# A change to a kernel

A Trainium2 kernel in Tile. Each change is traced through the code before it is run; then its result is given, and at the end why.

## The inputs

From the reference program:

~~~python
D_MODEL = 2048
BATCH = 1
SEQ = 256
DEPTH = 1
MIX_WIDTH = D_MODEL
ATTN_WIDTH = MIX_WIDTH // 2
CONV_WIDTH = MIX_WIDTH - ATTN_WIDTH
HEAD_DIM = 128
N_HEADS = ATTN_WIDTH // HEAD_DIM
CONV_GROUP = 128
N_CONV_GROUPS = CONV_WIDTH // CONV_GROUP
CONV_K = 3
IN_WIDTH = 3 * ATTN_WIDTH + 3 * CONV_WIDTH
MOBA_BLOCK = 256
MOBA_TOPK = 3
Q_CHUNK = 32
D_FF = 5632
FFN_CONV_K = 3
EPS = 1e-6
NEG_INF = -1e30
kernel_name = "hybrid_moba_shortconv_convffn_block"
_drawn_inputs = setup_inputs
def setup_inputs(seed: int = 0) -> dict:
    key = jax.random.key(seed)
    ks = jax.random.split(key, 20)
    f32 = jnp.float32
    nrm = lambda k, shape, s: jax.random.normal(k, shape, f32) * s
    gain = lambda k, shape: 1.0 + 0.02 * jax.random.normal(k, shape, f32)
    return {
        "x": jax.random.normal(ks[0], (BATCH, SEQ, D_MODEL), f32),
        "c": jax.random.normal(ks[1], (BATCH, D_MODEL), f32),
        "w_ada": nrm(ks[2], (DEPTH, D_MODEL, 6 * D_MODEL), 0.5 * D_MODEL ** -0.5),
        "b_ada": nrm(ks[3], (DEPTH, 6 * D_MODEL), 0.02),
        "norm1_g": gain(ks[4], (DEPTH, D_MODEL)),
        "w_in": nrm(ks[5], (DEPTH, D_MODEL, IN_WIDTH), D_MODEL ** -0.5),
        "q_norm_g": gain(ks[6], (DEPTH, HEAD_DIM)),
        "k_norm_g": gain(ks[7], (DEPTH, HEAD_DIM)),
        "conv_w": nrm(ks[8], (DEPTH, CONV_K, CONV_WIDTH), CONV_K ** -0.5),
        "conv_b": nrm(ks[9], (DEPTH, CONV_WIDTH), 0.02),
        "attn_out_g": gain(ks[10], (DEPTH, ATTN_WIDTH)),
        "conv_out_g": gain(ks[11], (DEPTH, CONV_WIDTH)),
        "w_out": nrm(ks[12], (DEPTH, MIX_WIDTH, D_MODEL), MIX_WIDTH ** -0.5),
        "norm2_g": gain(ks[13], (DEPTH, D_MODEL)),
        "w_ffn_up": nrm(ks[14], (DEPTH, D_MODEL, 2 * D_FF), D_MODEL ** -0.5),
        "ffn_conv_w": nrm(ks[15], (DEPTH, FFN_CONV_K, 2 * D_FF), FFN_CONV_K ** -0.5),
        "ffn_conv_b": nrm(ks[16], (DEPTH, 2 * D_FF), 0.02),
        "w_ffn_down": nrm(ks[17], (DEPTH, D_FF, D_MODEL), D_FF ** -0.5),
    }
def setup_inputs(seed=0):
    import zlib
    import numpy as np
    out = dict(_drawn_inputs(seed))
    spreads = {}
    factors = {'norm1_g': 7.366,
     'q_norm_g': 8.0,
     'k_norm_g': 8.0,
     'conv_b': 8.0,
     'attn_out_g': 8.0,
     'conv_out_g': 8.0,
     'norm2_g': 8.0,
     'ffn_conv_b': 8.0}
    for name, (base, spread) in spreads.items():
        noise = np.random.default_rng([zlib.crc32(name.encode()), seed]).standard_normal(out[name].shape)
        drawn = base * np.exp(spread * noise) if base else spread * noise
        out[name] = __import__('jax').numpy.asarray(drawn.astype(out[name].dtype))
    for name, factor in factors.items():
        out[name] = (out[name] * factor).astype(out[name].dtype)
    return out
~~~

## The kernel

This version passes the check below. Parts that the changes do not touch are left out, as marked.

~~~python
from contextlib import ExitStack
import concourse.bass as bass
import concourse.tile as tile
from concourse import mybir
from concourse.masks import make_identity
from concourse._compat import with_exitstack
F32 = mybir.dt.float32
F32R = mybir.dt.float32r
AF = mybir.ActivationFunctionType
ALU = mybir.AluOpType
AX = mybir.AxisListType
P = 128
D = 2048
S = 256
NK = D // P
ATT = 1024
HD = 128
NH = 8
DFF = 5632
EPS = 1e-6
SCALE = HD ** -0.5
NEG = -1e30
SH1, SC1, G1, SH2, SC2, G2 = range(6)
CFG = {'plan': [['a', 0, 6], ['b', 0, 6], ['u', 6, 7], ['d', [[1, 's'], [0, 's'], [3, 's'], [2, 'AB'], [4, 's']]],
          ['u', 7, 11], ['d', [[6, 's'], [5, 'AB'], [8, 's'], [7, 'AB'], [9, 'AB']]], ['u', 11, 17],
          ['d', [[11, 's'], [10, 'AB'], [13, 's'], [12, 'AB'], [15, 's'], [14, 'AB']]], ['u', 17, 22]],
 'last': 16,
 'gate_rows': [30, 32, 34, 36, 38, 40, 46, 48, 50, 52, 54, 56, 58, 60, 62, 64],
 'unit_act': [0, 1, 2, 3, 4, 5, 6, 7],
 'join': [[-17, -14], [-10, -6]],
 'ada': [[2, 0, 2048, False, 26, 22], [5, 0, 2048, False, 40, 32],
         [0, 8, 512, True, 11, 12], [3, 8, 512, False, 55, 7], [4, 0, 1024, False, 23, 22], [0, 4, 512, True, 4, 6],
         [0, 12, 512, False, 17, 4], [1, 4, 512, False, 4, 6], [4, 12, 512, False, 67, 8], [1, 8, 1024, False, 9, 8],
         [4, 8, 512, False, 64, 8], [3, 0, 1024, False, 46, 10]],
 'bufs': [38, 6, 6, 3, 5],
 'early': [[0, 8], [0, 4], [1, 8], [1, 4]],
 'early_ada': [[1, 0, 128, True], [0, 0, 128, True], [1, 1, 128, True], [0, 1, 128, True], [1, 2, 256, True],
               [0, 2, 256, True]],
 'early_loads': [('a0.0', 0, 8), ('a0.0', 8, 16), ('a1.0', 0, 8), ('a1.0', 8, 16), ('w0', 0, 1), ('w0', 1, 2),
 ('w0', 2, 4), ('w1', 0, 2), ('a2.0', 0, 8), ('a2.0', 8, 16), ('a3.0', 0, 8), ('a3.0', 8, 16),
 ('w1', 2, 4), ('w2', 0, 4), ('w3', 0, 4), ('a4.0', 0, 8), ('a4.1', 0, 8), ('w4', 0, 4),
 ('a5.0', 0, 8), ('a5.1', 0, 8), ('w5', 0, 4)],
 'early_seq': ['raw 1', 'ada 0 0 0 8', 'ada 0 0 8 16', 'adev 0', 'cols 0', 'raw 2 3', 'x0', 'ada 1 0 0 8', 'rT',
 'x1', 'hf 0', 'tr 6 7', 'norm 4', 'hv 0 0 1', 'ada 1 0 8 16', 'adev 1', 'cols 1', 'hh 0', 'hl 0',
 'hi 0 1 2', 'lo 0 0 1', 'mm c0 0 01', 'mm c1 0 01', 'lo 0 1 2', 'mm c0 0 2', 'mm c1 0 2', 'norm 5',
 'hi 0 2 4', 'lo 0 2 4', 'mm x0 0', 'norm 6 7', 'hi 1 0 2', 'lo 1 0 2', 'ev c0', 'mm x1 0', 'ev c1',
 'mm v0 0', 'ada 2 0 0 16', 'adev 2', 'cols 2', 'hf 1', 'ev x0', 'ada 3 0 0 8', 'mm v1 0',
 'ada 3 0 8 16', 'adev 3', 'cols 3', 'hh 1', 'hl 1', 'hi 2 0 4', 'lo 2 0 4', 'mm x1 1', 'hi 3 0 4',
 'lo 3 0 4', 'ev x1', 'mm v0 1', 'mm v1 1', 'ev v0', 'norm 1 2 3', 'mm c0 1', 'hi 1 2 4',
 'lo 1 2 4', 'ev v1', 'mm c1 1', 'ev c0', 'ada 4 0 0 8', 'mm x0 1', 'ev c1', 'ada 4 1 0 8',
 'adev 4', 'cols 4', 'split 4', 'ev x0', 'mm g0 0', 'mm g0 1', 'ada 5 0 0 8', 'mm g1 0',
 'ada 5 1 0 8', 'adev 5', 'cols 5', 'ch 2 3', 'ev g0', 'mm g1 1', 'split 5', 'ev g1'],
 'turns': [['q', 0, 2], ['q', 2, 4], ['c', 2, 4], ['k', 0, 4],
           ['g', 2, 4], ['x', 2, 4], ['x', 4, 8], ['v', 2, 4], ['g1', 4, 8], ['k1', 4, 8], ['v0', 4, 8], ['c', 4, 8],
           ['g0', 4, 8], ['v1', 4, 8], ['q1', 4, 8], ['q0', 4, 16], ['k0', 4, 8], ['k0', 8, 16], ['v0', 8, 16],
           ['q1', 8, 12], ['q1', 12, 16], ['k1', 8, 16], ['v1', 8, 16], ['c0', 8, 16], ['x0', 8, 16], ['g0', 8, 16],
           ['x1', 8, 16], ['c1', 8, 16], ['g1', 8, 16]],
 'fill': [[3, 12]],
 'fill_at': [0, 14, 11],
 'tr3': 0,
 'keep': {},
 'taps': [1, 0, 0],
 'sslag': 1,
 'split': 8,
 'heads': [2, 8, 8, 4, 5, 5, 4, 4],
 'head_steps': [1, 1, 2, 3, 5],
 'conv': [[1, 3, 3, 3, 5, 8, 8, 8], [1, 2, 3, 2, 2, 3, 5, 5]],
 'qk': [[3, 5], [3, 7]],
 'norms': [52, 55],
 'x1': 47,
 'fcols': 14,
 'vload': 17,
 'slag': [[1, 3], [4, 9]],
 'hold': [1, 1, 0],
 'evac': [1, 1, 1],
 'sq': [5, 8, 2],
 'tr': [4, 7, 3],
 'part': 2,
 'up': [0, 1, 3],
 'gate': [-10, -9, -2, -1],
 'cls': {'add': 2,
         'h2_rest': 1,
         'att_n': 1,
         'qk_norm': 0,
         'out_norm': 0,
         'cols': -1,
         'conv_q': 0,
         'att_q': -1,
         'up_gate': 2,
         'hold_a': 2,
         'spread': 1,
# ... lines 92 to 145 left out
):
    nc = tc.nc
    mm = nc.tensor.matmul
    act = nc.scalar.activation
    V = nc.vector
    const = ctx.enter_context(tc.tile_pool(name="const", bufs=1))
    sb = ctx.enter_context(tc.tile_pool(name="sb", bufs=1))
    ps = ctx.enter_context(tc.tile_pool(name="ps", bufs=1, space=bass.MemoryType.PSUM))
    ctx.enter_context(tc.manual_schedule())
    def bank(name):
        return ps.tile([P, 512], F32, tag="b", bufs=8, name=name)
    N_T2K, N_T1K, N_RAW, N_HL, N_T4K = CFG["bufs"]
    def t2k(name, dt=F32):
        return sb.tile([P, 512], dt, tag="t2k", bufs=N_T2K, name=name)
    def t1k(name, dt=F32):
        return sb.tile([P, 256], dt, tag="t1k", bufs=N_T1K, name=name)
    def small(n, name):
        return sb.tile([P, n], F32, tag="small", bufs=16, name=name, padded_shape=[P, 32])
    def t4k(name, dt=F32):
        return sb.tile([P, 1024], dt, tag="t4k", bufs=N_T4K, name=name)
    def rows(t, srcs, queue):
        at = 0
        for src, r in srcs:
            queue.dma_start(t[at:at + r, :], src)
            at += r
    def by_p(v):
        return v.rearrange("(r p) -> r p", p=P)
# ... lines 173 to 176 left out
    ident = const.tile([P, P], F32, name="ident")
    make_identity(nc, ident)
    ones = const.tile([P, P], F32, name="ones")
    nc.vector.memset(ones, 1.0)
    onesr = const.tile([P, P], F32R, name="onesr")
    V.tensor_copy(onesr, ones)
    mask = const.tile([P, P], F32, name="mask")
# ... lines 184 to 186 left out
    maskb, identb = (const.tile([P, P], mybir.dt.bfloat16, name=n) for n in ("maskb", "identb"))
# ... lines 188 to 190 left out
    def to_cols(v, n, name):
        p = bank("pv_" + name)
        nc.tensor.transpose(p[:, :n], v[:n, :], ident[:n, :n])
        t = const.tile([P, n], F32, name=name)
        act(t, p[:, :n], AF.Copy)
        return t
    def rsqrt_a(ss, n, scale):
        m, t = small(n, "rsm"), small(n, "rst")
        V.tensor_scalar(m, ss, scale, EPS, op0=ALU.mult, op1=ALU.add)
        act(t, m, AF.Sqrt)
        return m, t
    def rsqrt_b(r, m, t):
        V.reciprocal(out=r, in_=t)
        V.scalar_tensor_tensor(out=t, in0=r, scalar=-0.5, in1=r, op0=ALU.mult, op1=ALU.mult)
        V.tensor_tensor(out=t, in0=t, in1=m, op=ALU.mult)
        V.scalar_tensor_tensor(out=r, in0=t, scalar=1.5, in1=r, op0=ALU.add, op1=ALU.mult)
    def rsqrt(r, ss, n, scale):
        rsqrt_b(r, *rsqrt_a(ss, n, scale))
    pending, ready = [], []
    def want(issue):
        pending.append(issue)
    etiles = {}
    def load_next():
        while pending and isinstance(pending[0], tuple) and pending[0][0] in etiles:
            key, issue = pending.pop(0)
            issue(etiles[key])
        if not pending:
            return
        e = pending.pop(0)
        if e is None:
            return
        if isinstance(e, Ada):
            e.home()
            return
        t = sb.tile([P, 4, 512], F32, tag="raw", bufs=N_RAW, name="raw")
        if isinstance(e, tuple):
            etiles[e[0]] = t
            e[1](t)
        else:
            e(t)
            ready.append(t)
    def take():
        t = ready.pop(0)
        return t
    def w_load(w, k0, nk, cols):
        def issue(t):
            if len(cols) == 1:
                a, n = cols[0]
                nc.sync.dma_start(
                    t[:, :nk, :n], w[0, k0 * P:(k0 + nk) * P, a:a + n].rearrange("(k p) f -> p k f", p=P))
            else:
                at = 0
                for a, n in cols:
                    nc.sync.dma_start(
                        t[:, :nk, at:at + n],
                        w[0, k0 * P:(k0 + nk) * P, a:a + n].rearrange("(k p) f -> p k f", p=P))
                    at += n
        return issue
    splits, halfway = [], []
    held = []
    def split_hi(nk, gate=None):
        t = held.pop(0) if nk == "B" else take()
        n = {"A": 3, "B": 4}.get(nk, nk)
        if gate is not None:
            w = t[:, :nk]
            V.tensor_tensor(out=w, in0=w, in1=gB[gate].unsqueeze(1).to_broadcast([P, nk, 512]), op=ALU.mult)
        hi = sb.tile([P, 4, 512], F32R, tag="hi", bufs=N_HL, name="hi")
        act(hi[:, :n], t[:, :n], AF.Copy)
        if nk == "A":
            b = sb.tile([P, 4, 512], F32, tag="raw", bufs=N_RAW, name="sums")
# ... lines 261 to 265 left out
    def split_lo():
        t, hi, half = halfway.pop(0)
        nk = {"A": 3, "B": 4}.get(half, half)
        lo = sb.tile([P, 4, 512], F32R, tag="lo", bufs=N_HL, name="lo")
        V.tensor_tensor(out=lo[:, :nk], in0=t[:, :nk], in1=hi[:, :nk].bitcast(F32), op=ALU.subtract)
        splits.append((hi, lo))
        load_next()
    csil = const.tile([P, NK], F32, name="csil")
    crep = const.tile([P, NK, 32], F32, name="crep")
    A1 = const.tile([P, NK], F32, name="A1")
    B1 = const.tile([P, NK], F32, name="B1")
    A2 = const.tile([P, NK], F32, name="A2")
    B2 = const.tile([P, NK], F32, name="B2")
    class Ada:
        def __init__(self, part, c0, n, pe):
            self.part, self.c0, self.n, self.pe = part, c0, n, pe
            self.rows = 2048 // n
            self.tiles = NK // self.rows
            self.nch = n // P
            self.acc = None
            self.two = []
        def want(self, r, i=0, n=0):
            a = self.part * D + self.c0 * P
            k0 = r * self.rows
            n = n or self.rows
            def issue(t):
                nc.sync.dma_start(self.view(t)[:, i:n], w_ada[0, (k0 + i) * P:(k0 + n) * P, a:a + self.n]
                                  .rearrange("(k p) f -> p k f", p=P))
            return issue
        def home(self):
            what = f"ada{self.part}_{self.c0}"
            self.acc = sb.tile([P, 4, 512], F32, tag="raw", bufs=N_RAW, name=what).rearrange("p a b -> p (a b)")
            nc.gpsimd.memset(self.acc, 0.0)
            a = self.part * D + self.c0 * P
            nc.gpsimd.dma_start(self.acc[0:1, :], b_ada[0:1, a:a + self.n])
        def view(self, t):
            return t.rearrange("p a b -> p (a b)").rearrange("p (k f) -> p k f", f=self.n)
        def consume(self, r, t=None, js=None):
            t = self.view(take() if t is None else t)
            if r == 0 and self.acc is None:
                what = f"ada{self.part}_{self.c0}"
                self.acc = (bank(what) if self.pe else t4k(what) if self.n > 512 else t2k(what))[:, :self.n]
            for j in js or range(self.rows):
                i = self.rows * r + j
# ... lines 310 to 321 left out
        def gate(self):
            return self.part in (G1, G2)
        def evac(self):
            if self.pe:
                ev = t2k(f"adae{self.part}_{self.c0}")[:, :self.n]
                act(ev, self.acc, AF.Copy)
                self.acc = ev
        def sum_rows(self):
            p = bank(f"adab{self.part}")
            for j in range(4):
                q = slice(32 * j, 32 * j + 32)
                mm(p[q, :], ones[:, :32], self.acc[:, 512 * j:512 * j + 512], start=True, stop=True,
                   tile_position=(0, 32 * j))
            r = t2k(f"adar{self.part}")
            act(r, p, AF.Copy)
            for j in range(4):
                nc.gpsimd.dma_start(gsum[self.part == G2:(self.part == G2) + 1, 512 * j:512 * j + 512],
                                    r[32 * j:32 * j + 1, :])
        def spread(self):
            i = int(self.part == G2)
            nc.gpsimd.dma_start(self.acc, gsum[i:i + 1, :].to_broadcast([P, D]))
            for f in range(4):
                gB[self.part, f] = self.acc[:, 512 * f:512 * f + 512]
        def cols(self, bare=False):
            m = self.nch
            z = small(8, "adaz")[:, :m]
            for h in range(0, m, 4):
                n = min(4, m - h)
                p = bank(f"adac{self.part}_{self.c0}")
                for k in range(n):
                    nc.tensor.transpose(p[:, k * P:(k + 1) * P], self.acc[:, (h + k) * P:(h + k + 1) * P], ident)
# ... lines 353 to 356 left out
                else:
                    for k in range(n):
                        act(self.acc[:, (h + k) * P:(h + k + 1) * P], p[:, k * P:(k + 1) * P], AF.Copy,
                            accum_out=z[:, h + k:h + k + 1])
            done.update((self.part, self.c0 + k) for k in range(m))
            b = bcol[:, self.part * NK + self.c0:self.part * NK + self.c0 + m]
            s = slice(self.c0, self.c0 + m)
            if bare:
                return z, b
# ... lines 366 to 371 left out
    gsum = nc.dram_tensor("gate_sums", (2, D), F32, kind="Internal").ap()
    gB = {}
    slots, tasks, extra = [], {}, {}
    def at(i, f, *a):
        tasks.setdefault(i, []).append((CFG["cls"].get(f.__name__, 0), f, a))
    done = set()
    now = [0]
# ... lines 379 to 381 left out
    QK = ["q0", "k0", "v0", "q1", "k1", "v1"]
    CV = ["c0", "x0", "g0", "c1", "x1", "g1"]
    COL = {"q0": 0, "q1": 1, "k0": 2, "k1": 3, "v0": 4, "v1": 5, "g0": 6, "g1": 7, "c0": 8, "c1": 9,
           "x0": 10, "x1": 11}
    def halves(v):
        return v[:, :256], v[:, 256:]
    def mm_tok(key, hi, lo, kts, nk, first, last, by_t=False, halves=False):
        if first:
            mainp[key] = [bank(f"m{key}{t}") for t in range(3 if halves else 2)]
        parts = [(0, 0, slice(0, 512))]
        parts += [(1, 1, slice(0, 256)), (1, 2, slice(256, 512))] if halves else [(1, 1, slice(0, 512))]
# ... lines 393 to 403 left out
    def evac_in(f):
        if in_last.get(f) == now[0]:
            done.add(f)
        for t in range(2):
            p = mainp[f][t]
            if (f, t) not in pacc:
                pacc[f, t] = t2k(f"pa_{f}{t}")
                act(pacc[f, t], p, AF.Copy)
            else:
                V.tensor_tensor(out=pacc[f, t], in0=p, in1=pacc[f, t], op=ALU.add)
    in_last = {}
    def pair_load(k, f):
        def issue(t):
            nc.sync.dma_start(t.rearrange("p (k h) f -> p k (h f)", k=2),
                              w_in[0, k * P:(k + 2) * P, COL[f] * 512:COL[f] * 512 + 1024]
                              .rearrange("(k p) f -> p k f", p=P))
        return issue
    EARLY = [tuple(e) for e in CFG["early"]]
    def block_load(n, a, b):
        k, c = EARLY[n]
        def issue(t):
            nc.sync.dma_start(t[:, a:b].rearrange("p a b -> p (a b)"),
                              w_in[0, k * P:(k + 1) * P, (c + a) * 512:(c + b) * 512])
        return issue
# ... lines 428 to 441 left out
    for i, (fs, k) in enumerate(turns):
        def near(f, d):
            u = uses[f]
            n = u.index(i) + d
            return 0 <= n < len(u) and abs(u[n] - i) <= CFG["keep"].get(f, CFG["near"])
        def go(hi, lo, fs=fs, k=k, new=[not near(f, -1) for f in fs], end=[not near(f, 1) for f in fs]):
            m = 4 // len(fs)
            for h, f in enumerate(fs):
                mm_tok(f, hi[:, h::len(fs)], lo[:, h::len(fs)], [hT[k + j] for j in range(m)], m, new[h], end[h])
# ... lines 451 to 456 left out
    N_IN = len(slots)
    mixT = {}
    x1, x1T = {}, {}
    ss2 = const.tile([P, 4, 2], F32, name="ss2")
    rAC = {}
    def load_x():
        for t in range(2):
            for f in range(4):
                x1[t, f] = t2k(f"x1_{t}{f}")
                nc.sync.dma_start(x1[t, f], x[0, t * P:(t + 1) * P, f * 512:(f + 1) * 512])
    def evac_a(f):
        done.add("ea")
        for t in range(2):
            y = t2k(f"y{f}{t}")
            V.scalar_tensor_tensor(out=y, in0=mainp["A", f][t], scalar=rAC["A"][:, t:t + 1], in1=gB[G1, f],
                                   op0=ALU.mult, op1=ALU.mult)
            V.tensor_tensor(out=x1[t, f], in0=y, in1=x1[t, f], op=ALU.add)
    ya = {}
    def hold_a(f):
        assert ("A", f) in done
        for t in range(2):
            ya[t, f] = t2k(f"y{f}{t}")
            act(ya[t, f], mainp["A", f][t], AF.Copy, scale=rAC["A"][:, t:t + 1])
    def evac_out(f):
        assert ("C", f) in done
        done.add(f"ev{f}")
        for t in range(2):
            y = ya[t, f]
            V.scalar_tensor_tensor(out=y, in0=mainp["C", f][t], scalar=rAC["C"][:, t:t + 1], in1=y,
                                   op0=ALU.mult, op1=ALU.add)
            V.tensor_tensor(out=y, in0=y, in1=gB[G1, f], op=ALU.mult)
            V.tensor_tensor(out=x1[t, f], in0=y, in1=x1[t, f], op=ALU.add)
    def sq_out(f):
        assert f"ev{f}" in done
        done.add(f"sq{f}")
        for t in range(2):
            act(t2k("x1s"), x1[t, f], AF.Square, accum_out=ss2[:, f, t:t + 1])
    def rows_of(t, f):
        return out[0, t * P:(t + 1) * P, f * 512:(f + 1) * 512]
    def spill(f):
        assert f"sq{f}" in done and f"tr{f}" in done
        for t in range(2):
            nc.scalar.dma_start(rows_of(t, f), x1.pop((t, f)))
    def unspill(f):
        for t in range(2):
            x1[t, f] = t2k(f"x1_{t}{f}")
            nc.sync.dma_start(x1[t, f], rows_of(t, f))
    def tr_out(f):
        assert f"ev{f}" in done
        done.add(f"tr{f}")
        for h in range(2):
            p = bank(f"x1t{f}{h}")
            for k in range(2):
                for t in range(2):
                    nc.tensor.transpose(p[:, k * 256 + t * P:k * 256 + (t + 1) * P],
                                        x1[t, f][:, (2 * h + k) * P:(2 * h + k + 1) * P], ident)
            x1T[f * 2 + h] = t2k(f"x1T{f}{h}")
            act(x1T[f * 2 + h], p, AF.Copy)
    def ss_part():
        assert {"sq0", "sq1", "sq2"} <= done
        done.add("part")
        V.tensor_reduce(out=ss2[:, 3], in_=ss2[:, :3].rearrange("p f t -> p t f"), axis=AX.X, op=ALU.add)
        V.tensor_scalar(ss2[:, 3], ss2[:, 3], 1.0 / D, EPS, op0=ALU.mult, op1=ALU.add)
        act(small(2, "pre"), ss2[:, 3], AF.Sqrt)
# ... lines 521 to 523 left out
        def go(hi, lo, part=part, f=f, k=k, tf=n == len(seq) - 1):
            mm_tok((part, f), hi, lo, [mixT[k + j] for j in range(4)], 4, k % 8 == 0, k % 8 == 4, tf, (part, f) == ("C", 3))
            if k % 8 == 4:
                done.add((part, f))
# ... lines 528 to 538 left out
    N_OUT = len(slots)
    h2T, gT, zp = {}, {}, {}
    nrm = {}
    def evac_c(f):
# ... lines 543 to 546 left out
        y = [t2k(f"z{f}{t}") for t in range(2)]
        def one(t, s, i):
            V.scalar_tensor_tensor(out=y[t][:, s], in0=g[i][:, :s.stop - s.start], scalar=r[:, t:t + 1], in1=gB[G1, f][:, s],
                                   op0=ALU.mult, op1=ALU.mult)
            if i == 2:
                V.scalar_tensor_tensor(out=ss2[:, 3, 1:2], in0=q[:, 1:2], scalar=1.0 / D, in1=ss2[:, 3, 1:2],
                                       op0=ALU.mult, op1=ALU.add)
            V.tensor_tensor(out=x1[t, f][:, s], in0=y[t][:, s], in1=x1[t, f][:, s], op=ALU.add)
            act(t2k("x1s")[:, s], x1[t, f][:, s], AF.Square, accum_out=q[:, i:i + 1])
        def root(t, i):
            V.scalar_tensor_tensor(out=m[:, t:t + 1], in0=q[:, i:i + 1], scalar=1.0 / D, in1=ss2[:, 3, t:t + 1],
                                   op0=ALU.mult, op1=ALU.add)
            act(nrm["t"][:, t:t + 1], m[:, t:t + 1], AF.Sqrt)
# ... lines 560 to 567 left out
    def diag(t):
        r = nrm["r"][:, t:t + 1]
        rsqrt_b(r, nrm["m"][:, t:t + 1], nrm["t"][:, t:t + 1])
        nrm["d", t] = t1k("n2d")[:, :P]
        V.tensor_scalar(nrm["d", t], ident, r, None, op0=ALU.mult)
# ... lines 573 to 587 left out
    def h2_rest(ks):
        h2_chunks(ks, rB[0])
    def h2_chunks(ks, rB):
        assert all((part, c) in done for part in (SC2, SH2) for c in ks)
# ... lines 592 to 624 left out
    def pair(t):
        return t.rearrange("p (k t) -> p k t", k=2)
# ... lines 627 to 649 left out
    ub, uy = {}, {}
    def up_sum(grp, one):
        new = grp not in ub
        if one:
# ... lines 654 to 675 left out
    def up_conv(grp):
        uy[grp] = [t2k(f"uy{grp}") for _ in range(2)]
        for w in range(2):
            conv3(ub[grp][w], uy[grp][w], fcols[:3], fcols[3], w * 44 + 2 * grp, CFG["taps"][1] if grp < CFG["taps"][2] else 0)
        del ub[grp]
    def up_silu(grp):
        act(uy[grp][0], uy[grp][0], AF.Silu)
# ... lines 683 to 701 left out
        hi, lo = t2k(f"gh{grp}", F32R), t2k(f"gl{grp}", F32R)
# ... lines 703 to 708 left out
    def fold(f):
        return f >= CFG["fold"]
# ... lines 711 to 724 left out
    def gate_down(f):
        done.add(f"gd{f}")
        for t in range(2):
            V.tensor_tensor(out=dacc[t, f], in0=dacc[t, f], in1=gB[G2, f], op=ALU.mult)
            V.tensor_tensor(out=x1[t, f], in0=dacc[t, f], in1=x1[t, f], op=ALU.add)
    scr = nc.dram_tensor("down_sums", (2, 8, P, 512), F32, kind="Internal").ap()
    begun, summed = set(), set()
    def evac_sum(seg, cp, j):
        p, y = mainp["U", seg, cp][j], t2k("pu")
        if j in CFG["unit_act"]:
            act(y, p, AF.Copy)
        else:
            V.tensor_copy(y, p)
        if (cp, j) in summed:
            nc.gpsimd.dma_start(scr[cp, j], y, accum_op=ALU.add)
        else:
            nc.gpsimd.dma_start(scr[cp, j], y)
        summed.add((cp, j))
    joined = {}
    def join_load(cp):
        joined[cp] = [t2k("ju") if (cp, j) in summed else None for j in range(8)]
        for j, y in enumerate(joined[cp]):
            if y is not None:
                nc.sync.dma_start(y, scr[cp, j])
    def join_sum(cp):
        p2, q3, p1, q4, q7, q6, q5, x22 = joined.pop(cp)
        sub, add = ALU.subtract, ALU.add
        if p1 is not None:
            for o, x, y, f in ((q6, q6, p1, sub), (p2, p2, p1, add), (q7, q6, q7, sub), (q6, q6, q5, sub),
                               (q4, q4, q7, sub), (q7, q7, q5, sub), (q3, q3, q6, add), (x22, x22, q7, add)):
                V.tensor_tensor(out=o, in0=x, in1=y, op=f)
        for t, n, y in ((0, 0, p2), (0, 1, q3), (1, 0, q4), (1, 1, x22)):
            dacc[t, 2 * cp + n] = y
    STD = {(0, 0): 0, (0, 1): 1, (1, 0): 3, (1, 1): 7}
    USE = {"s": (0, 1, 3, 7), "A": (0, 1, 2), "B": (3, 4, 5, 6)}
# ... lines 760 to 776 left out
        def go(hi, lo):
            st = gS[grp][half == "B"]
            for low in (False, True):
                for n, j in enumerate(USE[half]):
                    key, (a, b) = (seg, cp, j), st[n]
                    if low:
                        mm(bank_of(key), a, lo[:, n], start=False, stop=j in ends)
                    else:
                        mm(bank_of(key), a, hi[:, n], start=key not in begun, stop=False)
                        begun.add(key)
                        mm(bank_of(key), b, hi[:, n], start=False, stop=False)
        return go
    def bank_of(key):
        seg, cp, j = key
        m = mainp.setdefault(("U", seg, cp), {})
        if j not in m:
            m[j] = bank(f"u{j}")
        return m[j]
    UNITS = {grp for ph in CFG["plan"] if ph[0] == "d" for grp, kind in ph[1] if kind != "s"}
    def pair_w(grp, cp):
        def issue(t):
            nc.sync.dma_start(t.rearrange("p (k h) f -> p k (h f)", k=2),
                              w_down[0, 2 * grp * P:(2 * grp + 2) * P, cp * 1024:(cp + 1) * 1024]
                              .rearrange("(k p) f -> p k f", p=P))
        return issue
    cut = [CFG["split"]]
    UP_SLOTS, LATE = [], set()
    def up_slots(grp, ka, kb, one, hold):
        for k in range(ka, kb, 4):
            def go(hi, lo, k=k):
# ... lines 807 to 835 left out
            slots.append((w_load(w_up, k, 4, [(grp * 256, 256), (DFF + grp * 256, 256)]), 4, go))
        at(len(slots), up_sum, grp, one)
        if kb == NK:
            lag = CFG["up0"][grp] if grp < len(CFG["up0"]) else [0, 1, 1] if grp == 21 else CFG["up"]
            for n, f in zip(lag, (up_conv, up_silu, up_gate)):
                at(len(slots) + hold + n, f, grp)
    def down_slots(seg, groups):
        for cp in range(2):
            run = [(grp, h) for grp, kind in groups for h in kind]
            last = {j: i for i, (_, h) in enumerate(run) for j in USE[h]}
            for i, (grp, h) in enumerate(run):
                ends = [j for j in USE[h] if last[j] == i]
                go = down_std(seg, cp, grp, ends) if h == "s" else down_unit(seg, cp, grp, h, ends)
                slots.append((pair_w(grp, cp) if h != "B" else None, 4 if h == "s" else h, go))
                LATE.add(len(slots))
                for j in ends:
                    at(len(slots), evac_sum, seg, cp, j)
    for n, (what, *a) in enumerate(CFG["plan"]):
# ... lines 854 to 856 left out
        for grp in range(*a):
            ka, kb = {"a": (0, CFG["split"]), "b": (CFG["split"], NK), "u": (0, NK)}[what]
            then = CFG["plan"][n + 1] if n + 1 < len(CFG["plan"]) and grp == a[1] - 1 else "u"
            hold = 0
            if then[0] == "d" and grp > 5 and grp not in (g for g, _ in then[1]):
                hold = 2 * sum(len(kind) for _, kind in then[1])
            up_slots(grp, ka, kb, what == "a" and grp < CFG["direct"], hold)
# ... lines 864 to 878 left out
        def go(hi, lo, f=f, k=k, n=n):
            last = k + n == kb
            mm_tok(("D", f), hi, lo, [gT[k + j] for j in range(n)], n, k == ka, last, last, f == 3)
# ... lines 882 to 887 left out
    def spread_loads(g, a, span, late=0):
        for r in range(g.tiles):
            s = a + (r // 2 * 2 if (g.part, g.c0) in CFG["twos"] else r) * span // g.tiles
            if g.part == G2:
                s = UP_SLOTS[CFG["gate_rows"][r]]
# ... lines 893 to 899 left out
        else:
            at(s + 2, g.cols)
        ready_at.update({(g.part, g.c0 + k): s + 2 for k in range(g.nch)})
    early_ada = [Ada(*e) for e in CFG["early_ada"]]
    for g in early_ada:
        ready_at.update({(g.part, g.c0 + k): 0 for k in range(g.nch)})
    def h_chunks(ks):
        assert all((part, k) in done for k in ks for part in (SC1, SH1))
        for k in ks[::2]:
            t, hi, lo = t2k("hf"), t2k(f"h{k}", F32R), t2k(f"hl{k}", F32R)
            for j in range(2):
                s = slice(j * 256, (j + 1) * 256)
                act(t[:, s], xnT[k // 2][:, s], AF.Identity, scale=A1[:, k + j:k + j + 1], bias=B1[:, k + j:k + j + 1])
                hT[k + j] = hi[:, s], lo[:, s]
            act(hi, t, AF.Copy)
            V.tensor_tensor(out=lo, in0=t, in1=hi.bitcast(F32), op=ALU.subtract)
    fill = []
    for part, c0 in CFG["fill"]:
        g = Ada(part, c0, 512, True)
        fill += [(g, r) for r in range(g.tiles)]
    n0, n1, n2 = CFG["fill_at"]
    extra.setdefault(N_OUT - 1, []).extend(fill[:n0])
    fill_a, fill_b = fill[n0:n0 + n1], fill[n0 + n1:n0 + n1 + n2]
    for i, (g, r) in enumerate(fill):
        if i >= n0 + n1 + n2:
            extra.setdefault(N_OUT + (i - n0 - n1 - n2) // 2, []).append((g, r))
        if r == g.tiles - 1:
            a = N_OUT + 1 + max(0, (i - n0 - n1 - n2) // 2)
            at(a, g.evac)
            at(a + 1, g.cols)
            ready_at.update({(g.part, g.c0 + k): a + 1 for k in range(4)})
    for part, c0, n, pe, a, span, *late in CFG["ada"]:
        spread_loads(Ada(part, c0, n, pe), a, span, *late)
    by_slot = {}
    for k in range(max(g.c0 + g.nch for g in early_ada), NK):
        by_slot.setdefault(max(ready_at[SC1, k], ready_at[SH1, k]) + CFG["h_lag"], []).append(k)
    for i, ks in by_slot.items():
# ... lines 937 to 940 left out
    ssq = const.tile([P, 32], F32, name="ssq")
    rqk = const.tile([P, 32], F32, name="rqk")
    ssA = const.tile([P, 2], F32, name="ssA")
    def col(which, t, h):
        return (h // 4) * 16 + (0 if which == "q" else 8) + t * 4 + h % 4
    def qk_stat(f):
        which, half = f[0], int(f[1])
        done.add(f + "s")
        assert f in done
        for t in range(2):
            y = t2k("sqj")
            for j in range(4):
                i = col(which, t, 4 * half + j)
                act(y[:, j * P:(j + 1) * P], pacc[f, t][:, j * P:(j + 1) * P], AF.Square,
                    accum_out=ssq[:, i:i + 1])
    def qk_rs(half):
        return ssq[:, 16 * half:16 * half + 16], rqk[:, 16 * half:16 * half + 16]
    rs = {}
    def qk_root(half):
        assert f"q{half}s" in done and f"k{half}s" in done
        rs[half] = rsqrt_a(qk_rs(half)[0], 16, 1.0 / HD)
    def qk_norm(half):
        rsqrt_b(qk_rs(half)[1], *rs[half])
        done.add(f"qk{half}")
        i = col("q", 0, 4 * half)
        V.tensor_scalar(rqk[:, i:i + 8], rqk[:, i:i + 8], SCALE, None, op0=ALU.mult)
        for t in range(2):
            i = col("k", t, 4 * half)
            for j in range(4):
                y = pacc[f"k{half}", t][:, j * HD:(j + 1) * HD]
                act(y, y, AF.Copy, scale=rqk[:, i + j:i + j + 1])
    att = {}
    ssC = const.tile([P, 2], F32, name="ssC")
    def att_t(h):
        assert f"qk{h // 4}" in done
        p = bank(f"at{h}")
        for i, w in enumerate("qk"):
            for t in range(2):
                nc.tensor.transpose(p[:, i * 256 + t * P:i * 256 + (t + 1) * P],
                                    pacc[f"{w}{h // 4}", t][:, (h % 4) * P:(h % 4 + 1) * P], ident)
        qT, kT = t1k("qT"), t1k("kT")
        act(qT, p[:, :256], AF.Copy, scale=gain["q"])
        act(kT, p[:, 256:], AF.Copy, scale=gain["k"])
        att[h] = [qT, kT]
    def att_s(h):
        qT, kT = att[h]
        p = bank(f"as{h}")
        mm(p[:, :128], qT[:, :128], kT[:, :128], start=True, stop=False)
        mm(p[:, :128], identb, maskb, start=False, stop=True)
# ... lines 990 to 1000 left out
    def att_n(h):
        s, z, _ = att[h]
        r = small(2, "r")
        V.reciprocal(out=r, in_=z)
        act(s[:, :128], s[:, :128], AF.Copy, scale=r[:, 0:1])
        act(s[:, 128:], s[:, 128:], AF.Copy, scale=r[:, 1:2])
        att[h] = (s,)
    def att_p(h):
        s, = att[h]
        p = bank(f"ap{h}")
        for j in range(3):
            nc.tensor.transpose(p[:, j * P:(j + 1) * P], s[:, j * P:(j + 1) * P], ident)
        pt = t2k("pt")[:, :384]
        act(pt, p[:, :384], AF.Copy)
        att[h] = pt, None, None, None
    def att_o(h):
        assert f"v{h // 4}" in done
        pt, *_, none = att[h]
        assert none is None and len(_) == 2
        p = bank(f"ao{h}")
        v = [pacc[f"v{h // 4}", t][:, (h % 4) * P:(h % 4 + 1) * P] for t in range(2)]
        mm(p[:, :256], v[0], pt[:, :256], start=True, stop=False)
        mm(p[:, 128:256], v[1], pt[:, 256:], start=False, stop=True)
        both = h // 2 in two
        if not both:
            two[h // 2] = t2k("my"), t2k("sq")
        y, q = two[h // 2]
        one = slice(h % 2 * 256, h % 2 * 256 + 256)
        act(y[:, one], p[:, :256], AF.Copy, scale=gain["A"][:, h:h + 1])
        act(q[:, one], p[:, :256], AF.Square)
        if both:
            hi, lo = t2k("mixh", F32R), t2k("mixl", F32R)
# ... lines 1033 to 1037 left out
    def ss_cols(w):
        p = bank("ss" + w)
        n = sums[w].shape[1] // 256
        for t in range(2):
            for j in range(n):
                a = j * 256 + t * P
                mm(p[:, t:t + 1], sums[w][:, a:a + P], ones[:, 0:1], start=j == 0, stop=j == n - 1)
        V.tensor_copy(ssA if w == "A" else ssC, p[:, :2])
        done.add("ss" + w)
    def add_square(w, q, first, last):
        if first:
            sums[w] = q
            return
        V.tensor_tensor(out=sums[w], in0=sums[w], in1=q, op=ALU.add)
        if last:
            if CFG["sslag"]:
                at(now[0] + CFG["sslag"], ss_cols, w)
            else:
                ss_cols(w)
    def att_q(h):
        assert h % 2 and h in mixT and h - 1 in mixT
        done.update((f"ss{h - 1}", f"ss{h}"))
        add_square("A", two[h // 2][1], len([1 for g in range(8) if f"ss{g}" in done]) == 2,
                   all(f"ss{g}" in done for g in range(8)))
    def out_norm(w, s):
        assert "ss" + w in done
        r = const.tile([P, 2], F32, name="r" + w)
        rsqrt(r, s, 2, 1.0 / ATT)
        rAC[w] = r
    for half in range(2):
# ... lines 1068 to 1073 left out
        for j in range(4):
            h = 4 * half + j
            for i, f in zip([0] + CFG["head_steps"], (att_t, att_s, att_n, att_p, att_o, att_q)):
                if f is not att_q:
                    at(n + CFG["heads"][h] + i, f, h)
                elif j % 2:
# ... lines 1080 to 1082 left out
    def conv_p(half):
        assert f"c{half}" in done and f"x{half}" in done
        done.add(f"p{half}")
        for t in range(2):
            a, b = pacc[f"c{half}", t], pacc[f"x{half}", t]
            V.tensor_tensor(out=a, in0=a, in1=b, op=ALU.mult)
    def tr_tok(f, h):
        p = bank(f"tr{f}{h}")
        for k in range(2):
            for t in range(2):
                nc.tensor.transpose(p[:, k * 256 + t * P:k * 256 + (t + 1) * P],
                                    pacc[f, t][:, (2 * h + k) * P:(2 * h + k + 1) * P], ident)
        return p
    def conv_c(half, h):
        assert f"p{half}" in done
        p, c = t2k("cp"), t2k("cv")
        act(p, tr_tok(f"c{half}", h), AF.Copy)
        i = 4 * half + 2 * h
        conv3(p, c, gain["cw"], gain["cb"], i, CFG["taps"][0])
        cv[half, h] = c
    def conv_g(half, h):
        assert f"g{half}" in done
        done.add(f"gm{half}{h}")
        V.tensor_tensor(out=cv[half, h], in0=tr_tok(f"g{half}", h), in1=cv[half, h], op=ALU.mult)
    def conv_m(half, h):
        assert f"gm{half}{h}" in done
        c = cv.pop((half, h))
        hi, lo, y = t2k("mixh", F32R), t2k("mixl", F32R), t2k("my")
        for k in range(2):
            i, s = 4 * half + 2 * h + k, slice(k * 256, (k + 1) * 256)
            act(y[:, s], c[:, s], AF.Copy, scale=gain["C"][:, i:i + 1])
            mixT[8 + i] = hi[:, s], lo[:, s]
        act(hi, y, AF.Copy)
        act(c, c, AF.Square)
        V.tensor_tensor(out=lo, in0=y, in1=hi.bitcast(F32), op=ALU.subtract)
        cq[half, h] = c
    def conv_q(half):
        done.add(f"cq{half}")
        for h in range(2):
            add_square("C", cq.pop((half, h)), half == 0 and h == 0, half == 1 and h == 1)
# ... lines 1123 to 1133 left out
    at(CFG["norms"][1], out_norm, "C", ssC)
    at(CFG["x1"], load_x)
    LA = CFG["la"]
    consume = []
    for key, a, b in CFG["early_loads"]:
        if key[0] == "w" and int(key[1:]) < len(EARLY):
            want((key, block_load(int(key[1:]), a, b)))
        elif key[0] == "w":
            want(slots[int(key[1:])][0])
        else:
            g, r = key[1:].split(".")
            want((key, early_ada[int(g)].want(int(r), a, b)))
    for i in range(len(EARLY), len(slots)):
        if i == N_OUT:
            consume += [("a", g, r) for g, r in fill_a + fill_b]
        e = [("a", g, r) for g, r in extra.get(i, [])]
        w = [("w", i + LA)] if i + LA < len(slots) else []
        consume += e + w if i in CFG["x_first"] else w + e
# ... lines 1152 to 1157 left out
    for t in range(2):
        r = sb.tile([P, 4, 512], F32, tag="hi", bufs=N_HL, name="xr").rearrange("p a b -> p (a b)")
        nc.sync.dma_start(r, x[0, t * P:(t + 1) * P, :])
        xr.append(r)
    for _ in range(N_RAW):
        load_next()
    ccol = to_cols(vc, 16, "ccol")
    act(csil, ccol, AF.Silu)
    V.tensor_copy(crep, csil.unsqueeze(2).to_broadcast([P, NK, 32]))
    s2 = small(2, "n1t")
    junk = sb.tile([P, 4, 512], F32, tag="lo", bufs=N_HL, name="j1").rearrange("p a b -> p (a b)")
    for t in range(2):
        act(junk, xr[t], AF.Square, accum_out=s2[:, t:t + 1])
    xnT, xnP = {}, {}
    def xn_tr(*js, ts=(0, 1)):
        for t in ts:
            for j in js:
                if j not in xnP:
                    xnP[j] = bank(f"xn{j}")
                for k in range(2):
                    nc.tensor.transpose(xnP[j][:, k * 256 + t * P:k * 256 + (t + 1) * P],
                                        xr[t][:, (2 * j + k) * P:(2 * j + k + 1) * P], ident)
    xn_tr(1, 2, 3, 4, 5, ts=(0,))
    vbc = to_cols(vb, nb, "vbc")
    g1n, bcol = vbc[:, 0:16], vbc[:, 16:112]
    xn_tr(1, 2, 3, 4, 5, ts=(1,))
    r1 = small(2, "n1r")
    rsqrt(r1, s2, 2, 1.0 / D)
    diags = [t1k("n1d")[:, :P] for _ in range(2)]
    for d, t in zip(diags, range(2)):
        V.tensor_scalar(d, ident, r1[:, t:t + 1], None, op0=ALU.mult)
    def xn_raw(*js):
        for j in js:
            xnT[j] = t2k(f"xnT{j}")
            act(xnT[j], xnP.pop(j), AF.Copy)
    def xn_norm(*js):
        for j in js:
            v = xnP.pop(j) if j in xnP else xnT[j]
            if j not in xnT:
                xnT[j] = t2k(f"xnT{j}")
            V.tensor_tensor(out=pair(xnT[j]), in0=pair(v), in1=rT.unsqueeze(1).to_broadcast([P, 2, 256]), op=ALU.mult)
    one = {"sp": {}, "h": {}}
    def first_h(k, v):
        one["h"][k] = t1k("hf")
        V.tensor_scalar(one["h"][k], v, A1[:, k:k + 1], bcol[:, SH1 * NK + k:SH1 * NK + k + 1], op0=ALU.mult, op1=ALU.add)
    def first_hi(k, z):
        hT[k] = halves(t2k(f"h{k}", F32R))
        act(hT[k][0], one["h"][k], AF.Identity, bias=z)
    def first_lo(k, z):
        V.scalar_tensor_tensor(out=hT[k][1], in0=one["h"][k], scalar=z, in1=hT[k][0].bitcast(F32),
                               op0=ALU.add, op1=ALU.subtract)
    def e_split(n, a, b, on_v):
        if n not in one["sp"]:
            one["sp"][n] = [sb.tile([P, 4, 512], F32R, tag=g, bufs=N_HL, name=g) for g in ("hi", "lo")]
        w, (hi, lo) = etiles[f"w{n}"], one["sp"][n]
        if on_v:
            V.tensor_copy(hi[:, a:b], w[:, a:b])
        else:
            act(hi[:, a:b], w[:, a:b], AF.Copy)
    def e_lo(n, a, b):
        w, (hi, lo) = etiles[f"w{n}"], one["sp"][n]
        V.tensor_tensor(out=lo[:, a:b], in0=w[:, a:b], in1=hi[:, a:b].bitcast(F32), op=ALU.subtract)
        if b == 4:
            load_next()
    def e_mm(f, k, n, terms, begin, end):
        hi, lo = one["sp"][n]
        h = COL[f] % 4
        if begin:
            mainp[f] = [bank(f"m{f}{t}") for t in range(2)]
        for i in terms:
            w, v = ((hi, 0), (hi, 1), (lo, 0))[i]
            for t in range(2):
                mm(mainp[f][t], hT[k][v][:, t * P:(t + 1) * P], w[:, h], start=begin and i == 0, stop=end and i == 2)
    seq = CFG["early_seq"]
    opened = set()
    zs = {}
    for pos, tok in enumerate(seq):
        what, *a = tok.split()
        if what == "mm":
            f, k, *terms = a
            n = {v: m for m, v in enumerate(EARLY)}[int(k), COL[f] // 4 * 4]
            rest = [e.split() for e in seq[pos + 1:] if e.split()[:2] in (["mm", f], ["ev", f])]
            e_mm(f, int(k), n, [int(c) for c in terms[0]] if terms else [0, 1, 2], f not in opened,
                 not rest or rest[0][0] == "ev")
            opened.add(f)
        elif what == "ev":
            opened.remove(a[0])
            evac_in(a[0])
        elif what in ("hi", "hv"):
            n, i, j = map(int, a)
            e_split(n, i, j, what == "hv")
        elif what == "lo":
            e_lo(*map(int, a))
        elif what == "ada":
            g = early_ada[int(a[0])]
            r, i, j = (list(map(int, a[1:])) + [0, 0, g.rows])[:3] if len(a) == 1 else map(int, a[1:])
            g.consume(r, etiles[f"a{a[0]}.{r}"], list(range(i, j)))
        elif what == "adev":
            early_ada[int(a[0])].evac()
        elif what == "cols":
            g = early_ada[int(a[0])]
            z = g.cols(g.part == SH1 and g.n == P)
            if z:
                zs[g.c0] = z[0]
        elif what == "x0":
            xn0 = bank("xn0")
            for k in range(2):
                for t in range(2):
                    mm(xn0[:, k * 256 + t * P:k * 256 + (t + 1) * P], xr[t][:, k * P:(k + 1) * P], diags[t],
                       start=True, stop=True)
        elif what == "x1":
            xn1 = t1k("xn1")
            act(xn1, xn0[:, 256:], AF.Copy)
        elif what == "rT":
            pr = bank("n1b")
            for t in range(2):
                mm(pr[:, t * P:(t + 1) * P], ones, diags[t], start=True, stop=True)
            rT = t1k("n1rT")
            act(rT, pr[:, :256], AF.Copy)
        elif what == "tr":
            xn_tr(*map(int, a))
        elif what == "raw":
            xn_raw(*map(int, a))
        elif what == "norm":
            xn_norm(*map(int, a))
        elif what == "hf":
            first_h(int(a[0]), xn0[:, :256] if a[0] == "0" else xn1)
        elif what == "hh":
            first_hi(int(a[0]), zs[int(a[0])])
        elif what == "hl":
            first_lo(int(a[0]), zs[int(a[0])])
        elif what == "ch":
            h_chunks(list(map(int, a)))
        elif what == "split":
            split_hi(slots[int(a[0])][1])
            split_lo()
        else:
            assert False, tok
    assert not opened, opened
    vecs = []
    def load_v():
        v1, vf = t1k("v1")[:, :P], t2k("vf")
        rows(v1, [(by_p(norm2_g[0]), 16), (conv_w[0].rearrange("k (r p) -> (k r) p", p=P), 24),
                  (by_p(conv_b[0]), 8), (by_p(attn_out_g[0]), 8), (by_p(conv_out_g[0]), 8),
                  (q_norm_g, 1), (k_norm_g, 1)], nc.gpsimd)
        vecs.append(v1)
        for k, src in enumerate((fcw[0, 0], fcw[0, 1], fcw[0, 2], fcb[0])):
            vecs.append(vf[:, k * P:(k + 1) * P])
            rows(vecs[-1], [(by_p(src), 88)], nc.gpsimd)
    fcols, gain = [], {}
    def ffn_cols():
        v1c = to_cols(vecs[0], 66, "v1c")
        gain.update(n2=v1c[:, 0:16], cw=[v1c[:, 16 + 8 * k:24 + 8 * k] for k in range(3)], cb=v1c[:, 40:48],
                    A=v1c[:, 48:56], C=v1c[:, 56:64], q=v1c[:, 64:65], k=v1c[:, 65:66])
        for k, v in enumerate(vecs[1:]):
            fcols.append(to_cols(v, 88, f"fc{k}"))
    at(CFG["vload"], load_v)
    at(CFG["vload"] + CFG["fcols"], ffn_cols)
    for i in range(len(EARLY), len(slots)):
        more = i + LA < len(slots)
        hi_late = i == N_OUT or i in CFG["hi_late"] or i in LATE
        last = i in CFG["x_first"]
        if more and not hi_late and not last:
            split_hi(slots[i + LA][1], gated.get(i + LA))
        now[0] = i
        todo = sorted(tasks.pop(i, []), key=lambda e: e[0])
        for c, f, a in todo:
            if c < 2:
                f(*a)
        if more and hi_late and not last:
            split_hi(slots[i + LA][1], gated.get(i + LA))
        if more and not last:
            split_lo()
        for c, f, a in todo:
            if c == 2:
                f(*a)
        hi, lo = splits.pop(0)
        slots[i][2](hi, lo)
        for g, r in extra.get(i, []):
            g.consume(r)
        if more and last:
            split_hi(slots[i + LA][1], gated.get(i + LA))
            split_lo()
    for i in sorted(tasks):
        for _, f, a in sorted(tasks[i], key=lambda e: e[0]):
            f(*a)
_INS = ['x', 'c', 'w_ada', 'b_ada', 'norm1_g', 'w_in', 'q_norm_g', 'k_norm_g', 'conv_w', 'conv_b',
        'attn_out_g', 'conv_out_g', 'w_out', 'norm2_g', 'w_ffn_up', 'ffn_conv_w', 'ffn_conv_b',
        'w_ffn_down']
_OUTS = [((1, 256, 2048), 'float32')]
def kernel(**inputs):
# ... lines 1349 to 1355 left out
    for name in _INS:
        a = _np.ascontiguousarray(inputs[name])
        arrays[f"in_{name}_dram"] = a
        args.append(nc.dram_tensor(f"in_{name}_dram", a.shape, _mybir.dt.from_np(a.dtype), kind="ExternalInput").ap())
    for i, (shape, dtype) in enumerate(_OUTS):
        dt = _mybir.dt.from_np(_np.dtype(dtype))
        args.append(nc.dram_tensor(f"out_{i}_dram", shape, dt, kind="ExternalOutput").ap())
# ... lines 1363 to 1368 left out
~~~

## The check

Each version is built for the chip and then run in the instruction-level simulator with its race detector on. The run must end, and the outputs must be finite and agree with the reference within bounds. A version can fail by a data race, a semaphore race, a deadlock, NaN or inf, wrong values, a read of memory that it has not written, or a refusal by the build. The simulator fills memory that was never written with NaN and refuses most reads of bytes that still belong to an earlier tile. Tile gives a tile its slot at its first write; tiles of one tag take their slots in the order in which the code first writes them, while other ready work may be reordered; a deadlock over slots is found when the kernel is built.

## Change 1, to the kernel above

~~~diff
--- before.py
+++ after.py
@@ -38,18 +38,19 @@
                [0, 2, 256, True]],
  'early_loads': [('a0.0', 0, 8), ('a0.0', 8, 16), ('a1.0', 0, 8), ('a1.0', 8, 16), ('w0', 0, 1), ('w0', 1, 2),
  ('w0', 2, 4), ('w1', 0, 2), ('a2.0', 0, 8), ('a2.0', 8, 16), ('a3.0', 0, 8), ('a3.0', 8, 16),
- ('w1', 2, 4), ('w2', 0, 4), ('w3', 0, 4), ('a4.0', 0, 8), ('a4.1', 0, 8), ('w4', 0, 4),
- ('a5.0', 0, 8), ('a5.1', 0, 8), ('w5', 0, 4)],
- 'early_seq': ['raw 1', 'ada 0 0 0 8', 'ada 0 0 8 16', 'adev 0', 'cols 0', 'raw 2 3', 'x0', 'ada 1 0 0 8', 'rT',
- 'x1', 'hf 0', 'tr 6 7', 'norm 4', 'hv 0 0 1', 'ada 1 0 8 16', 'adev 1', 'cols 1', 'hh 0', 'hl 0',
- 'hi 0 1 2', 'lo 0 0 1', 'mm c0 0 01', 'mm c1 0 01', 'lo 0 1 2', 'mm c0 0 2', 'mm c1 0 2', 'norm 5',
- 'hi 0 2 4', 'lo 0 2 4', 'mm x0 0', 'norm 6 7', 'hi 1 0 2', 'lo 1 0 2', 'ev c0', 'mm x1 0', 'ev c1',
- 'mm v0 0', 'ada 2 0 0 16', 'adev 2', 'cols 2', 'hf 1', 'ev x0', 'ada 3 0 0 8', 'mm v1 0',
- 'ada 3 0 8 16', 'adev 3', 'cols 3', 'hh 1', 'hl 1', 'hi 2 0 4', 'lo 2 0 4', 'mm x1 1', 'hi 3 0 4',
- 'lo 3 0 4', 'ev x1', 'mm v0 1', 'mm v1 1', 'ev v0', 'norm 1 2 3', 'mm c0 1', 'hi 1 2 4',
- 'lo 1 2 4', 'ev v1', 'mm c1 1', 'ev c0', 'ada 4 0 0 8', 'mm x0 1', 'ev c1', 'ada 4 1 0 8',
- 'adev 4', 'cols 4', 'split 4', 'ev x0', 'mm g0 0', 'mm g0 1', 'ada 5 0 0 8', 'mm g1 0',
- 'ada 5 1 0 8', 'adev 5', 'cols 5', 'ch 2 3', 'ev g0', 'mm g1 1', 'split 5', 'ev g1'],
+ ('w2', 3, 4), ('w3', 0, 2), ('w2', 0, 3), ('w1', 2, 4), ('w3', 2, 4), ('a4.0', 0, 8),
+ ('a4.1', 0, 8), ('w4', 0, 4), ('a5.0', 0, 8), ('a5.1', 0, 8), ('w5', 0, 4)],
+ 'early_seq': ['raw 1', 'ada 0 0 0 8', 'ada 0 0 8 16', 'adev 0', 'cols 0', 'raw 2 3', 'x0 0', 'hf 0',
+ 'ada 1 0 0 8', 'rT', 'x0 1', 'x1', 'hv 0 0 1', 'ada 1 0 8 16', 'adev 1', 'tr 6 7', 'cols 1',
+ 'hh 0', 'hl 0', 'hi 0 1 2', 'lo 0 0 1', 'mm c0 0 01', 'mm c1 0 01', 'lo 0 1 2', 'mm c0 0 2',
+ 'mm c1 0 2', 'norm 4 5', 'hi 0 2 4', 'lo 0 2 4', 'mm x0 0', 'hi 1 0 2', 'norm 6 7', 'lo 1 0 2',
+ 'ev c0', 'mm x1 0', 'ev c1', 'ada 2 0 0 16', 'adev 2', 'cols 2', 'hf 1', 'mm v0 0', 'ev x0',
+ 'ada 3 0 0 8', 'mm v1 0 0', 'ada 3 0 8 16', 'adev 3', 'mm v1 0 12', 'cols 3', 'hh 1', 'hl 1',
+ 'hi 2 3 4', 'lo 2 3 4', 'hi 3 0 2', 'lo 3 0 2', 'mm x1 1', 'mm v0 1', 'hi 2 0 3', 'lo 2 0 3',
+ 'ev x1', 'mm v1 1', 'ev v0', 'norm 1 2 3', 'mm c0 1', 'hi 1 2 4', 'lo 1 2 4', 'ev v1', 'mm c1 1',
+ 'hi 3 2 4', 'lo 3 2 4', 'ev c0', 'ada 4 0 0 8', 'mm x0 1', 'ev c1', 'ada 4 1 0 8', 'adev 4',
+ 'cols 4', 'split 4', 'ev x0', 'mm g0 0', 'mm g0 1', 'ada 5 0 0 8', 'mm g1 0', 'ada 5 1 0 8',
+ 'adev 5', 'cols 5', 'ch 2 3', 'ev g0', 'mm g1 1', 'split 5', 'ev g1'],
  'turns': [['q', 0, 2], ['q', 2, 4], ['c', 2, 4], ['k', 0, 4],
            ['g', 2, 4], ['x', 2, 4], ['x', 4, 8], ['v', 2, 4], ['g1', 4, 8], ['k1', 4, 8], ['v0', 4, 8], ['c', 4, 8],
            ['g0', 4, 8], ['v1', 4, 8], ['q1', 4, 8], ['q0', 4, 16], ['k0', 4, 8], ['k0', 8, 16], ['v0', 8, 16],
@@ -1196,7 +1197,7 @@
             if j not in xnT:
                 xnT[j] = t2k(f"xnT{j}")
             V.tensor_tensor(out=pair(xnT[j]), in0=pair(v), in1=rT.unsqueeze(1).to_broadcast([P, 2, 256]), op=ALU.mult)
-    one = {"sp": {}, "h": {}}
+    one, lows = {"sp": {}, "h": {}}, {}
     def first_h(k, v):
         one["h"][k] = t1k("hf")
         V.tensor_scalar(one["h"][k], v, A1[:, k:k + 1], bcol[:, SH1 * NK + k:SH1 * NK + k + 1], op0=ALU.mult, op1=ALU.add)
@@ -1217,7 +1218,8 @@
     def e_lo(n, a, b):
         w, (hi, lo) = etiles[f"w{n}"], one["sp"][n]
         V.tensor_tensor(out=lo[:, a:b], in0=w[:, a:b], in1=hi[:, a:b].bitcast(F32), op=ALU.subtract)
-        if b == 4:
+        lows[n] = lows.get(n, 0) + b - a
+        if lows[n] == 4:
             load_next()
     def e_mm(f, k, n, terms, begin, end):
         hi, lo = one["sp"][n]
@@ -1260,8 +1262,9 @@
             if z:
                 zs[g.c0] = z[0]
         elif what == "x0":
-            xn0 = bank("xn0")
-            for k in range(2):
+            if not xnT.get("0"):
+                xn0 = xnT["0"] = bank("xn0")
+            for k in map(int, a):
                 for t in range(2):
                     mm(xn0[:, k * 256 + t * P:k * 256 + (t + 1) * P], xr[t][:, k * P:(k + 1) * P], diags[t],
                        start=True, stop=True)
~~~

### Trace

1. Hunks in diff order.
 - `early_loads`: w2 loads as (3,4) then (0,3), w3 as (0,2) then (2,4), and w1 (2,4) moves behind both w2 pieces and w3 (0,2). Tag `raw`, 6 slots.
 - `early_seq`: `x0` splits into `x0 0` and `x0 1` around `hf 0`; `tr 6 7`, `norm`, and `mm v0 0` move; `mm v1 0` splits into terms 0 and 12; w2 and w3 are split in pieces. Tags `b` (8), `hi`/`lo` (3 each), `t1k` (6), `t2k` (38).
 - `lows` is a new dict; `e_lo` calls `load_next()` when the widths sum to 4.
 - `x0` allocates its bank once, keyed `"0"` in `xnT`, and loops over its arguments.

2. Loads. The six startup `load_next()` calls allocate a0.0, a1.0, w0, w1, a2.0, a3.0, in both versions. Left pending are a3.0 (8,16), w2 (3,4), w3 (0,2), w2 (0,3), w1 (2,4), w3 (2,4), a4.0.
 - Call 7 issues a3.0 (8,16) and allocates w2 with its block 3.
 - Call 8 finds w3 absent from `etiles` and allocates it with blocks 0 to 1.
 - Call 9 issues w2 (0,3), w1 (2,4), w3 (2,4), then allocates a4.0.
 Where `Ada.consume` calls `load_next` is partly left out. Likely each completed early tile makes a call, since the old stream must reach w4 before `split 4`, so calls 7 and 8 follow ada 0 and ada 1.

3. Does `lows` fire exactly once per block, and on time? w0: 1+1+2 reaches 4 at `lo 0 2 4`, which is call 9. w2: 1+3, at `lo 2 0 3`. w1: 2+2, at `lo 1 2 4`. w3: 2+2, at `lo 3 2 4`. The old `b == 4` test would have fired at `lo 2 3 4`, with blocks 0 to 2 unread; the sum does not. There are four firings, as before, so the queue state at the main loop is unchanged.

4. Is every block issued before its first read in code? `hi 2 3 4` reads w2 block 3 from call 7. `hi 3 0 2` reads call 8's blocks. `hi 2 0 3`, `hi 1 2 4` and `hi 3 2 4` read pieces issued at call 9, which precedes all three. `block_load` uses `t[:, a:b]` and columns `(c + a) * 512:(c + b) * 512`, so w2 (3,4) fetches columns 5632 to 6143 and (0,3) fetches 4096 to 5631: disjoint and complete.

5. Can the `raw` slots cycle? w2 takes a0.0's slot and w3 takes a1.0's. a4.0 needs a release, and w0's last reader is `lo 0 2 4`, just before call 9. The three partial DMAs are ahead of a4.0 on the sync queue, so no awaited piece sits behind it. a4.1 and w4 follow ada 2 and ada 3. a5.0 follows w2's last read, a5.1 w1's, w5 w3's. A slot is free at each.

6. Tags `hi` and `lo`. `hi` holds xr0 and xr1 first, so hi0 takes the third slot at `hv 0 0 1`. hi1 first writes at `hi 1 0 2`. Does anything read xr later? `for k in map(int, a)` in `x0 1` and `tr 6 7` are its last readers, both earlier. hi2 takes the other xr slot. hi3, at `hi 3 0 2`, needs hi0, whose users are c0, c1, x0, x1 with k=0; `mm x1 0` comes earlier. hi4 at `split 4` needs hi2, whose last user is `mm x0 1`, earlier. hi5 follows `mm g1 0` (hi1) and `mm g1 1` (hi3). For `lo`, junk is freed early and lo3 follows `mm x1 0`, so that tag closes likewise.

7. Which block does each matmul use? `h = COL[f] % 4`. x1 is 3: `mm x1 1` follows `hi 2 3 4` and `lo 2 3 4`. v0 is 0 and v1 is 1: their k=1 terms follow `hi 3 0 2` and `lo 3 0 2`. c0 1, c1 1 and x0 1 (blocks 0 to 2) follow `lo 2 0 3`. g0 and g1 with k=0 follow `lo 1 2 4`; with k=1 they follow `lo 3 2 4`. None reads a missing piece.

8. Split group v1. `mm v1 0 0` gives terms [0], `begin` true, next relevant token `mm`, so start on i=0 and no stop. `mm v1 0 12` finds v1 in `opened`, so it adds terms 1 and 2 with start false. `mm v1 1` runs 0, 1, 2, and stop lands on 2 because `ev v1` is next. The ada 3 matmuls between sit in another bank. The Trainium skill's PSUM page says a starting matmul clears bits only within its own 2 KiB bank and written quadrants, so v1's sum survives.

9. Split `x0`. The first call meets `xnT.get("0")` as None and allocates; the second should find the tile true and keep `xn0`. Truthiness of a tile object is not printed; an object is ordinarily true. Does `x0 1` damage columns 0 to 255? Its start clears bits, not data, by the same PSUM page, and `hf 0` already comes before it in code. `hf 0` on Vector reads the bank that `x0 1` then writes; Tile tracks that dependency and serializes the same bank. `x1` follows `x0 1`, so columns 256 to 511 are written. Other uses of `xnT` take integer keys, so `"0"` meets none of them.

10. Operands of `first_h`. `hf 0` needs A1 column 0, from `cols 0`, and bcol; both precede it. `hf 1` follows `cols 2` and `x1`. `hh 1` and `hl 1` follow `cols 3`, which sets `zs[1]`. The body of `cols` is partly left out, but its order against these readers is kept.

11. PSUM banks. After `raw 2 3`: xn4, xn5 = 2. xn0 3, ada1 4, n1b 5; after `rT`, `x1` and `adev 1`: 2. `tr 6 7`: 4. adac comes and goes. c0: 6, c1: 8, full. `norm 4 5` frees two, so `mm x0 0` makes 8. Does that norm wait on x0? It needs `rT` and its xn bank only; the Vector work ahead of it needs w0 pieces and h0, so nothing cycles. `norm 6 7` gives 6, `ev c0` 4, x1 6, `ev c1` 4, ada 2 5 then 4, `cols 2` likewise, v0 6, `ev x0` 4, ada 3 5, v1 7, `adev 3` 6, `cols 3` 7 then 6. Later counts are lower.

12. Small tags. `t1k`: two n1d, hf, n1rT, xn1, hf make six, and the earlier vcb is released after its transposes. `t2k`: xnT 7, h0 and h1 2, pacc at most 12, plus a few adae, well under 38. First-write order follows code order in both.

13. Weighing. No step found an unwritten read, a cycle, or a changed sum. The riskiest new access is `hi 2 0 3` and its relatives, reading pieces that are now issued late; the `lows[n] == 4` firing at `lo 0 2 4` closes it by issuing all three first. Second is the bank count of 8 at `mm x0 0`, closed by `norm 4 5` standing ahead. The remaining doubt is the unseen `consume` body and the truth test on a tile. The forecast is that the version should pass.

Verdict before the run: it passes the check (chance of passing: 90 in 100).

### Result

The version passed the check.

## Why change 1 passed

A near version deadlocked:

~~~text
DeadlockException: Deadlock detected!
Tile mv11_370 (needed by I-372, InstMatmult from kernel.py::1232) is waiting for a slot of tag 'b' of pool 'ps' (bufs=8); all of that tag's slots are held by ada0_1_360, mv00_352, mv01_353, mv10_369, mx00_291, mx01_292, mx10_311, mx11_312.
Tile raw_381 (needed by I-382, InstDMACopy from kernel.py::418) is waiting for a slot of tag 'raw' (without tag= or offset=, a tile's tag is its name) of pool 'sb' (bufs=6); all of that tag's slots are held by raw_113, raw_118, raw_192, raw_240, raw_289, raw_340.
If the tiles on a line above must be live at the same time, raise bufs= for their tag or give some of them another tag.
[cut]
~~~

From that version to this one:

~~~diff
--- before.py
+++ after.py
@@ -45,8 +45,8 @@
  'hh 0', 'hl 0', 'hi 0 1 2', 'lo 0 0 1', 'mm c0 0 01', 'mm c1 0 01', 'lo 0 1 2', 'mm c0 0 2',
  'mm c1 0 2', 'norm 4 5', 'hi 0 2 4', 'lo 0 2 4', 'mm x0 0', 'hi 1 0 2', 'norm 6 7', 'lo 1 0 2',
- 'ev c0', 'mm x1 0', 'ev c1', 'ada 2 0 0 16', 'adev 2', 'cols 2', 'hf 1', 'mm v0 0', 'ada 3 0 0 8',
- 'mm v1 0 0', 'ada 3 0 8 16', 'adev 3', 'mm v1 0 12', 'cols 3', 'hh 1', 'hl 1', 'ev x0', 'hi 2 3 4',
- 'lo 2 3 4', 'hi 3 0 2', 'lo 3 0 2', 'mm x1 1', 'mm v0 1', 'hi 2 0 3', 'lo 2 0 3', 'ev x1',
- 'mm v1 1', 'ev v0', 'norm 1 2 3', 'mm c0 1', 'hi 1 2 4', 'lo 1 2 4', 'ev v1', 'mm c1 1',
+ 'ev c0', 'mm x1 0', 'ev c1', 'ada 2 0 0 16', 'adev 2', 'cols 2', 'hf 1', 'mm v0 0', 'ev x0',
+ 'ada 3 0 0 8', 'mm v1 0 0', 'ada 3 0 8 16', 'adev 3', 'mm v1 0 12', 'cols 3', 'hh 1', 'hl 1',
+ 'hi 2 3 4', 'lo 2 3 4', 'hi 3 0 2', 'lo 3 0 2', 'mm x1 1', 'mm v0 1', 'hi 2 0 3', 'lo 2 0 3',
+ 'ev x1', 'mm v1 1', 'ev v0', 'norm 1 2 3', 'mm c0 1', 'hi 1 2 4', 'lo 1 2 4', 'ev v1', 'mm c1 1',
  'hi 3 2 4', 'lo 3 2 4', 'ev c0', 'ada 4 0 0 8', 'mm x0 1', 'ev c1', 'ada 4 1 0 8', 'adev 4',
  'cols 4', 'split 4', 'ev x0', 'mm g0 0', 'mm g0 1', 'ada 5 0 0 8', 'mm g1 0', 'ada 5 1 0 8',
~~~

The fragile place is the bank budget where v1 opens. Tag `b` has `bufs=8`. After `ev c1`, x0 and x1 hold 4 banks, and `mm v0 0` makes 6. In this version `ev x0` comes next and leaves 4; `ada 3 0 0 8` makes 5 and `mm v1 0 0` makes 7.

The near version put `ev x0` after `hl 1`. There, ada 3 raises the count to 7 and v1 asks for banks 8 and 9. The message names exactly this: `mv11_370` waits while `ada0_1_360`, the two v0 banks, `mv10_369` and the four x0 and x1 banks hold all eight. `ada0_1` is released by `adev 3`, which needs `ada 3 0 8 16`, written behind the blocked v1 matmul. The delayed `ev x0` is written behind `adev 3`. That these stay in order on their engines under `tc.manual_schedule()` is inferred; the message prints holders, not the whole cycle. The `raw_381` wait is likely a consequence, since stalled consumers keep six raw tiles.

The deciding rule is slot capacity with first writes in code order, given by the check's description and the message, together with the order on each engine that, as inferred above, `tc.manual_schedule()` fixes. Nothing from the near version reaches a chip.

The trace in hindsight. The forecast was right. Step 11 decided it with "v0 6, ev x0 4, ada 3 5, v1 7"; leaving out that evacuation gives 9. Step 12 is false in "pacc at most 12": the early sequence evacuates c0, c1, x0, x1, v0, v1, g0 and g1, so 16 tiles. Its list also omits the three `t2k` tiles of `ch 2 3`; with at most six `adae` the sum is 34, still under 38. Step 13's count of 8 at `mm x0 0`, with `norm 4 5` ahead of it, is true, but it does not name the other tight spot, where the near run broke: v1, protected by `ev x0`. Steps 2 and 5 rested on the left-out part of `consume`, step 9 on a guess about tile truthiness; the pass settles that this build and run accept both.

To carry over. When an interleaved matmul sequence opens accumulators earlier or moves an evacuation, count live PSUM banks at each new opening, and check that the evacuation freeing a bank is not written behind the matmul that needs it.
